# A change to a kernel

A Trainium2 kernel in raw Bass. Each change is traced through the code before it is run; then its result is given, and at the end why.

## The inputs

From the reference program:

~~~python
D_MODEL = 1024
BATCH = 1
SEQ = 512
DEPTH = 2
MLA_HEADS = 8
MLA_NOPE = 64
MLA_ROPE = 32
MLA_V = 64
Q_LORA = 256
KV_LORA = 256
DIFF_HEADS = 4
DIFF_D = 64
D_FF = 4 * D_MODEL
MLA_WIDTH = MLA_HEADS * MLA_V
DIFF_WIDTH = DIFF_HEADS * 2 * DIFF_D
D_MIX = MLA_WIDTH + DIFF_WIDTH
OFF_CQ = 0
OFF_CKV = OFF_CQ + Q_LORA
OFF_KR = OFF_CKV + KV_LORA
OFF_DQ = OFF_KR + MLA_ROPE
OFF_DK = OFF_DQ + DIFF_HEADS * 2 * DIFF_D
OFF_DV = OFF_DK + DIFF_HEADS * 2 * DIFF_D
P_IN = OFF_DV + DIFF_HEADS * 2 * DIFF_D
Q_BLOCK = 128
ROPE_THETA = 10000.0
EPS = 1e-6
SUBLN_EPS = 1e-5
kernel_name = "hybrid_mla_diffattn_alibi_encoder"
_drawn_inputs = setup_inputs
def setup_inputs(seed: int = 0) -> dict:
    key = jax.random.key(seed)
    ks = jax.random.split(key, 18)
    f32 = jnp.float32
    L = DEPTH
    def w(k, shape, fan_in):
        return jax.random.normal(k, shape, f32) * (fan_in ** -0.5)
    def gain(k, shape):
        return 1.0 + 0.01 * jax.random.normal(k, shape, f32)
    return {
        "x": jax.random.normal(ks[0], (BATCH, SEQ, D_MODEL), f32),
        "w_in": w(ks[1], (L, D_MODEL, P_IN), D_MODEL),
        "g_mix": gain(ks[2], (L, D_MODEL)),
        "g_q": gain(ks[3], (L, Q_LORA)),
        "g_kv": gain(ks[4], (L, KV_LORA)),
        "w_uq": w(ks[5], (L, Q_LORA, MLA_HEADS * (MLA_NOPE + MLA_ROPE)), Q_LORA),
        "w_ukv": w(ks[6], (L, KV_LORA, MLA_HEADS * (MLA_NOPE + MLA_V)), KV_LORA),
        "lam_q1": 0.1 * jax.random.normal(ks[7], (L, DIFF_D), f32),
        "lam_k1": 0.1 * jax.random.normal(ks[8], (L, DIFF_D), f32),
        "lam_q2": 0.1 * jax.random.normal(ks[9], (L, DIFF_D), f32),
        "lam_k2": 0.1 * jax.random.normal(ks[10], (L, DIFF_D), f32),
        "g_sub": gain(ks[11], (L, 2 * DIFF_D)),
        "w_out": w(ks[12], (L, D_MIX, D_MODEL), D_MIX),
        "g_mlp": gain(ks[13], (L, D_MODEL)),
        "w_up": w(ks[14], (L, D_MODEL, D_FF), D_MODEL),
        "w_down": w(ks[15], (L, D_FF, D_MODEL), D_FF),
        "g_final": gain(ks[16], (D_MODEL,)),
    }
def setup_inputs(seed=0):
    import zlib
    import numpy as np
    out = dict(_drawn_inputs(seed))
    spreads = {}
    factors = {'g_mix': 5.301,
     'g_q': 8.0,
     'g_kv': 8.0,
     'lam_q2': 4.606,
     'g_sub': 26.975,
     'g_mlp': 5.051,
     'g_final': 32.244}
    for name, (base, spread) in spreads.items():
        noise = np.random.default_rng([zlib.crc32(name.encode()), seed]).standard_normal(out[name].shape)
        drawn = base * np.exp(spread * noise) if base else spread * noise
        out[name] = __import__('jax').numpy.asarray(drawn.astype(out[name].dtype))
    for name, factor in factors.items():
        out[name] = (out[name] * factor).astype(out[name].dtype)
    return out
~~~

## The kernel

This version passes the check below. Parts that the changes do not touch are left out, as marked.

~~~python
import math
from contextlib import ExitStack
import concourse.bass as bass
from concourse import mybir
F32 = mybir.dt.float32
F32R = mybir.dt.float32r
ALU = mybir.AluOpType
ACT = mybir.ActivationFunctionType
AX_X = mybir.AxisListType.X
P = 128
SEQ, D_MODEL, DEPTH = 512, 1024, 2
KD = D_MODEL // P
TT = SEQ // P
MLA_HEADS, NOPE, ROPE, MLA_V = 8, 64, 32, 64
LORA = 256
KC = LORA // P
DIFF_HEADS, DIFF_D = 4, 64
D_FF = 4 * D_MODEL
QK = NOPE + ROPE
DIFF_W = DIFF_HEADS * 2 * DIFF_D
# ... lines 21 to 25 left out
EPS, SUBLN_EPS = 1e-6, 1e-5
# ... lines 27 to 38 left out
G_KV = G_Q + DEPTH * KC
G_SUB = G_KV + DEPTH * KC
G_ROWS = G_SUB + DEPTH
SLOPES = [2.0 ** (-8.0 * (h + 1) / DIFF_HEADS) for h in range(DIFF_HEADS)]
DSTEPS = DIFF_HEADS * TT
MSTEPS = MLA_HEADS * TT
STEPS = DSTEPS + MSTEPS
# ... lines 46 to 48 left out
SECOND_USES = HEAD_USES[2:4]
def fillers():
    fill = {n: [] for n in range(STEPS)}
    for g in range(2, DIFF_HEADS):
        n = TT * (g - 2)
        for use in (f"dk{g}", f"dq{g}"):
            fill[n].append((use, range(0, KD // 2)))
            fill[n + 1].append((use, range(KD // 2, KD)))
            n += 2
    for use, n in (("q0", 9), ("v0", 10), ("kp0", 11), ("v1", 13), ("q1", 14), ("v2", 16), ("q2", 17), ("v3", 18)):
        fill[n].append((use, range(KC)))
    for hd in range(MLA_HEADS - 2):
        n = DSTEPS + 1 + TT * hd
        if hd % 2 == 0:
            fill[n + 2].append((f"kp{hd // 2 + 1}", range(KC)))
        if hd:
            fill[n + hd % 2].append((f"q{hd + 2}", range(KC)))
    for j, (a, b) in enumerate(OUTD_STEPS):
        fill[a].append((f"outd{j}", range(0, 2)))
        fill[b].append((f"outd{j}", range(2, TT)))
    return fill
OUTD_STEPS = [(23, 24), (27, 28), (31, 32), (35, 36), (39, 40), (41, 42), (43, 44), (45, 46)]
FILL = fillers()
def ended(n):
    if n == -1:
        return SECOND_USES
    if n not in FILL:
        return []
    return [u for u, part in FILL[n] if part[-1] == {"o": TT, "d": KD}.get(u[0], KC) - 1]
FILL_USES = [u for n in range(STEPS) for u in ended(n)]
LAST_Q = f"q{MLA_HEADS - 1}"
HALVES = list(range(KD // 2, KD)) + list(range(KD // 2))
OUTM_USES = [f"outm{j}" for j in HALVES]
def mlp_order():
    order = [("up", 0)]
    for c in range(CHUNKS):
        if c + 1 < CHUNKS:
            order.append(("up", c + 1))
        order.append(("down", c))
# ... lines 88 to 112 left out
MISC = ["mix_c", "mix_b", "q_c", "q_b", "kv_c", "kv_b"]
for g in range(DIFF_HEADS):
    MISC += [f"pv{g}", f"sub{g}_c", f"sub{g}_b"]
MISC += [f"pv{DIFF_HEADS + h}" for h in range(MLA_HEADS)] + ["mlp_c", "mlp_b"]
MISC_AT = {m: k for k, m in enumerate(MISC)}
# ... lines 118 to 149 left out
    before = [a for a in range(b) if slots[a] == slots[b]]
# ... lines 151 to 154 left out
def trunk(nc, x, w_in, g_mix, g_q, g_kv, w_uq, w_ukv, lam_q1, lam_k1, lam_q2, lam_k2,
          g_sub, w_out, g_mlp, w_up, w_down, g_final, cst, out):
    at_byte = [16512]
    def place(name, shape, dt, at=None):
        size = 4 * int(math.prod(shape[1:]))
        if at is None:
            at = at_byte[0]
            at_byte[0] += -(-size // 32) * 32
        return nc.alloc_sbuf_tensor_at(name, shape, dt, offset=at)
# ... lines 164 to 187 left out
    c_hi = place("c_hi", [P, 2 * KC, SEQ], F32R)
    c_lo = place("c_lo", [P, 2 * KC, SEQ], F32R)
# ... lines 190 to 213 left out
    hid_lo.append(place(f"hid_lo{FC - 1}", [P, SEQ], F32R, at_byte[0] - 2 * kb))
# ... lines 215 to 218 left out
    rc = place("rc", [P, TT], F32)
# ... lines 220 to 224 left out
    lam_r = place("lam_r", [4, 2, DIFF_D], F32, region + 17 * kb)
    lam_s = place("lam_s", [4, 4], F32)
    lam_b = place("lam_b", [P, DEPTH], F32)
    nmx = place("nmx", [P, 6], F32)
    rsum = place("rsum", [P, 6], F32)
    ssq = place("ssq", [P, 2 * TT], F32)
    mean_left = place("mean_left", [P, TT], F32)
    coefs = place("coefs", [P, 6], F32)
    tabq = consts[:, C_TABQ:C_TABQ + SEQ]
    tabk = consts[:, C_TABK:C_TABK + SEQ]
    sign = consts[0:4, C_SIGN:C_SIGN + DEPTH]
    with ExitStack() as ctx:
        bank = [ctx.enter_context(nc.psum_tensor(f"bank{b}", [P, SEQ], F32)) for b in range(8)]
        MISC_BANK, SC_BANKS, TR_BANKS, DV_BANKS = bank[5], bank[2:5], bank[6:8], [bank[2], bank[3], bank[6], bank[7]]
        X_BANKS = [bank[b] for b in (4, 5, 6, 7, 2, 3, 4, 5)]
        Y_BANKS = ([bank[b] for b in (4, 6, 7, 0)], [bank[b] for b in (1, 2, 3, 5)])
        per_layer, counters = {}, []
        def counter(name, per):
            sem = ctx.enter_context(nc.semaphore(name))
            per_layer[id(sem)] = per
            counters.append(sem)
# ... lines 246 to 253 left out
        misc_done, misc_free = counter("misc_done", len(MISC)), counter("misc_free", len(MISC))
        u_hi_made, u_lo_made = counter("u_hi_made", 2 * KD), counter("u_lo_made", 2 * KD)
        sq_ready, ss_acc = counter("sq_ready", 2 * KD + 2 * KC), counter("ss_acc", 2 * KD + 2 * KC)
        pow_done = counter("pow_done", 4 + DIFF_HEADS)
        c_ready, c_hi_made, c_lo_made = (counter(n, 2 * KC) for n in ("c_ready", "c_hi_made", "c_lo_made"))
# ... lines 259 to 264 left out
        sc_done, sc_free = (counter(n, 2 * DSTEPS + MSTEPS) for n in ("sc_done", "sc_free"))
        mx_ready, e_ready = counter("mx_ready", MSTEPS), counter("e_ready", 2 * DSTEPS)
        coef_ready, t1_ready, w_ready = counter("coef_ready", STEPS), counter("t1_ready", DSTEPS), counter("w_ready", DSTEPS)
# ... lines 268 to 290 left out
        def val(sem, l, k):
            return (l + 1) * per_layer[id(sem)] + k
# ... lines 293 to 314 left out
        def block_used(l, b):
# ... lines 316 to 323 left out
            elif name in ("outd", "outm"):
                use = f"{name}{2 * i + 1}"
            elif name.startswith("up"):
                use = f"{name}_{i}"
            elif is_product(b):
                return prod_done, val(prod_done, l, product_at(int(name[4:]), i) + 2)
            elif name.startswith("down"):
# ... lines 331 to 334 left out
                name, i = BLOCKS[b]
                c, k = int(name[4:]), PRODUCTS[i][1]
                return raw_ready(l, c, k) if k in raw_of else (t_made, val(t_made, l, c * 4 + SUMS.index(k) + 1))
            s = STAGE[b]
            return stage_full[s], (l * STAGE.count(s) + STAGE[:b].count(s) + 1) * 16
        def o_tile(n):
            if n < DIFF_HEADS:
                return dq_hi[:, n, :], dq_lo[:, n, :]
            return u_hi[:, n - DIFF_HEADS, :], u_low(n - DIFF_HEADS)
        def d_keys(g):
            if g == DIFF_HEADS - 1:
                return dk_last[:, 0, :], dk_last[:, 1, :]
            return dk_hi[:, g, :], dk_lo[:, g, :]
        def q_tile(hd):
            return q_pack[:, (hd + 1) % 2, 0, :], q_pack[:, (hd + 1) % 2, 1, :]
        def p_slot(i):
            return (i + 2) % 4
        def e_slot(t):
            return e_t[:, t, :] if t < 4 else e_x[:, t - 4, :]
# ... lines 354 to 357 left out
        def cols(tile, base, l, per=1):
            return tile[:, bass.ds(l * per + base, 1)]
# ... lines 360 to 382 left out
        def _(sp):
            def load(l, b):
# ... lines 385 to 390 left out
                elif name == "uq":
                    src = w_uq[l][i * P:(i + 1) * P, :]
                    dst = stage[:, s, 0:MLA_HEADS * QK]
                elif name == "ukv":
                    src = w_ukv[l][i * P:(i + 1) * P, :]
                elif name == "kr":
                    src = w_in[l].rearrange("(k p) m -> p k m", p=P)[:, :, OFF_KR:OFF_DQ]
                    dst = stage[:, s, 0:KD * ROPE].rearrange("p (k m) -> p k m", k=KD)
                elif name in ("outd", "outm"):
# ... lines 400 to 440 left out
            for l in layers(sp):
                for b in LOADED[STAGES if l == 0 else 0:]:
# ... lines 443 to 448 left out
                    if l + 1 == DEPTH and BLOCKS[b] == ("up2", 0):
                        sp.wait_ge(misc_done, val(misc_done, l, MISC_AT["mlp_c"] + 1))
# ... lines 451 to 453 left out
                    if b == OUTD_AT + 1:
# ... lines 455 to 457 left out
                        sp.wait_ge(misc_done, val(misc_done, l, MISC_AT[f"pv{DIFF_HEADS - 1}"] + 1))
# ... lines 459 to 467 left out
        def _(pool):
# ... lines 469 to 472 left out
            nc.gpsimd.affine_select(out=ident[:, :], in_=ident[:, :], compare_op=ALU.not_equal, fill=1.0,
# ... lines 474 to 479 left out
            pool.wait_ge(w_hi_made, val(w_hi_made, 0, 1))
            nc.gpsimd.tensor_copy(w_hi[:, SLOT[1], :], stage[:, STAGE[1], :]).then_inc(w_hi_made, 1)
            def power(l, m, k, dst):
                pool.wait_ge(misc_free, val(misc_free, l, m + 1))
                nc.gpsimd.tensor_tensor(dst[:, :], rc[:, :], mhalf[:, :], ALU.pow).then_inc(pow_done, 1)
            def t1(l, i):
                pool.wait_ge(coef_ready, val(coef_ready, l, i + 1))
# ... lines 487 to 492 stand in the diff
                nc.gpsimd.tensor_scalar(e_t[:, t, :], e_t[:, t, :], coefs[:, t:t + 1], 1.0, ALU.mult, ALU.mult
                                        ).then_inc(p_ready, 1)
            def out_low(l, b):
                pool.wait_ge(w_hi_made, val(w_hi_made, l, b + 1))
                hi, st, _ = block_parts(b)
                nc.gpsimd.tensor_tensor(hi(w_lo, SLOT[b]), st(STAGE[b]), hi(w_hi, SLOT[b]).bitcast(F32),
                                        ALU.subtract).then_inc(w_lo_made["pool"], 1)
            def weight_sum(l, c, k, dst, a, b):
                nc.gpsimd.tensor_tensor(dst[:, :], a[:, :], b[:, :], ALU.subtract).then_inc(t_made, 1)
# ... lines 502 to 505 left out
            def hidden_low(l, c, k, src):
                q = QUADS.index(k)
                pool.wait_ge(qs_hi, val(qs_hi, l, c * 4 + q - 2))
                nc.gpsimd.tensor_tensor(quad_lo[:, q], src, quad_hi[:, q].bitcast(F32), ALU.subtract).then_inc(qs_lo, 1)
# ... lines 510 to 517 left out
            def products(l, c):
# ... lines 519 to 522 left out
                hidden_sum(l, c, "S1", s1[:, :, :], a21(c), a22(c), ALU.add)
                hidden_sum(l, c, "S3", a21(c), a11(c), a21(c), ALU.subtract)
# ... lines 525 to 527 left out
                hidden_sum(l, c, "S2", a11(c), s1[:, :, :], a11(c), ALU.subtract)
                hidden_sum(l, c, "S4", a12(c), a12(c), a11(c), ALU.subtract)
# ... lines 530 to 538 left out
            def query_low(l, hd):
                pool.wait_ge(q_hi_made, val(q_hi_made, l, hd + 1))
                nc.gpsimd.tensor_tensor(q_tile(hd)[1], tmp_y[:, 0, :], q_tile(hd)[0].bitcast(F32), ALU.subtract
                                        ).then_inc(q_lo_made, 1)
            for l in layers(pool):
                power(l, MISC_AT["mix_c"], 0, rs_mix)
                power(l, MISC_AT["q_c"], 1, rs)
                power(l, MISC_AT["kv_c"], 2, rs)
                pool.wait_ge(lam_done, 2)
                for n in range(1, STEPS + 1):
                    if n <= DSTEPS:
                        t1(l, n - 1)
                    else:
                        normalise(l, n - 1 - DSTEPS)
                    for use in ended(n - 2):
# ... lines 554 to 558 left out
                    if r == 0 and 0 <= g < DIFF_HEADS:
                        power(l, MISC_AT[f"sub{g}_c"], 3 + g, rs)
# ... lines 561 to 563 left out
                power(l, MISC_AT["mlp_c"], 3 + DIFF_HEADS, rs)
                for c in range(LAST):
                    products(l, c)
                for k, p in ((2, 2), (1, 3), (3, 4)):
                    pool.wait_ge(prod_read, val(prod_read, l, product_at(LAST - 1, p) + 2))
                    corner = corner_of[k]
                    nc.gpsimd.tensor_tensor(corner, corner, u2[:, :, :], ALU.add).then_inc(u2_added, 1)
# ... lines 571 to 573 left out
            for tt in range(TT):
                pool.wait_ge(mean_made, tt + 1)
                nc.gpsimd.tensor_tensor(rs[:, tt:tt + 1], rc[:, tt:tt + 1], mhalf[:, tt:tt + 1], ALU.pow).then_inc(rs_made, 1)
        @block.scalar
        def _(act):
            act.dma_start(g_rows[G_MIX:G_MIX + DEPTH * KD, :], g_mix.rearrange("l (t p) -> (l t) p", p=P)).then_inc(gm_in, 16)
            for w, r0, n in ((g_mlp, G_MLP, DEPTH * KD), (g_q, G_Q, DEPTH * KC),
                             (g_kv, G_KV, DEPTH * KC), (g_sub, G_SUB, DEPTH)):
# ... lines 582 to 588 left out
                    last = nc.scalar.activation(hi(w_hi, s)[:, :, d:d + n], st(r)[:, :, f:f + n], ACT.Copy)
                last.then_inc(w_hi_made, 1)
            def square(l, n, src):
                act.wait_ge(ss_acc, val(ss_acc, l, n - 1))
                nc.scalar.activation(tmp_s[:, n % 2, :], src, ACT.Square).then_inc(sq_ready, 1)
            def exp_diff(l, e):
                act.wait_ge(sc_free, val(sc_free, l, e + 1))
                t = e % 6
                nc.scalar.activation(e_slot(t), e_slot(t), ACT.Exp, scale=-1.0, bias=nmx[:, t:t + 1],
                                     accum_out=rsum[:, t:t + 1]).then_inc(e_ready, 1)
            def exp_mla(l, i):
                act.wait_ge(mx_ready, val(mx_ready, l, i + 1))
                act.wait_ge(tr_done, val(tr_done, l, DSTEPS + i - 3))
                if i < 4:
                    act.wait_ge(tr_done, val(tr_done, l, DSTEPS - 2 if i < 2 else DSTEPS))
                e = 2 * DSTEPS + i
                t = p_slot(i)
                nc.scalar.activation(e_t[:, t, :], SC_BANKS[e % 3][:, :], ACT.Exp, bias=nmx[:, t:t + 1],
                                     accum_out=rsum[:, t:t + 1]).then_inc(sc_free, 1)
            def hi_pt(l, n):
# ... lines 609 to 612 left out
                if n % TT == (TT // 2 if g > DIFF_HEADS else 0):
                    act.wait_ge(misc_done, val(misc_done, l, MISC_AT[f"pv{g - 1}"] + 1 if g else 0))
# ... lines 615 to 617 left out
            def gen(l, use):
                if use[0] == "d":
                    i = HEAD_USES.index(use)
                    act.wait_ge(*read_out(l, use))
                    nc.scalar.activation(dq_hi[:, i // 2, :] if i % 2 else d_keys(i // 2)[0], tmp_y[:, i % 2, :], ACT.Copy
                                         ).then_inc(d_hi_made, 1)
                    split(l, BLOCK_AT[(use, 0)] + RING)
                elif use[0] == "v":
                    tt = int(use[1:])
                    act.wait_ge(proj_done, val(proj_done, l, USE[use] + 1))
                    nc.scalar.activation(v_pack[:, tt, :, 0, :], bank[BANK[use]].rearrange("p (h c) -> p h c", h=MLA_HEADS),
                                         ACT.Copy).then_inc(v_hi_made, 1)
                elif use[0] == "k":
                    j = int(use[2:])
                    act.wait_ge(proj_done, val(proj_done, l, USE[use] + 1))
                    act.wait_ge(sc_done, val(sc_done, l, 2 * DSTEPS + TT * (2 * j - 2) if j else 2 * (DSTEPS - TT)))
                    if j == 1:
                        act.wait_ge(misc_done, val(misc_done, l, MISC_AT[f"pv{DIFF_HEADS - 1}"] + 1))
                    for p in range(2):
                        nc.scalar.activation(k_pack[0:NOPE, 2 * (j % 2) + p, 0, :],
                                             bank[BANK[use]][p * NOPE:(p + 1) * NOPE, :], ACT.Copy
                                             ).then_inc(k_hi_made, 1)
                elif use[0] == "q":
                    hd = int(use[1:])
                    act.wait_ge(*read_out(l, use))
                    act.wait_ge(sc_done, val(sc_done, l, 2 * DSTEPS + TT * (hd - 1) if hd else 2 * (DSTEPS - TT)))
                    nc.scalar.activation(q_tile(hd)[0], tmp_y[:, 0, :], ACT.Copy).then_inc(q_hi_made, 1)
            def pv_out(l, g):
                act.wait_ge(misc_done, val(misc_done, l, MISC_AT[f"pv{g}"] + 1))
                if g < DIFF_HEADS:
                    act.wait_ge(o_lo_made, val(o_lo_made, l, g))
                    nc.scalar.activation(tmp_s[:, 0, :], MISC_BANK[:, :], ACT.Copy)
                    nc.scalar.activation(tmp_s[:, 1, :], MISC_BANK[:, :], ACT.Square).then_inc(misc_free, 1)
                else:
                    act.wait_ge(misc_free, val(misc_free, l, MISC_AT[f"pv{g}"]))
                    nc.scalar.activation(tmp_s[0:MLA_V, 1, :], MISC_BANK[MLA_V:P, :], ACT.Copy).then_inc(o_half, 1)
            def o_split(l, n, t):
                if n < DIFF_HEADS:
                    act.wait_ge(misc_free, val(misc_free, l, MISC_AT[f"sub{n}_b"] + 1))
                else:
                    act.wait_ge(misc_free, val(misc_free, l, MISC_AT[f"pv{2 * n - DIFF_HEADS + 1}"] + 1))
# ... lines 659 to 699 left out
            for l in layers(act):
# ... lines 701 to 703 left out
                for k, use in enumerate(LATENT_USES):
# ... lines 705 to 710 left out
                    elif use != "ckv1":
# ... lines 712 to 725 left out
                                         ).then_inc(dv_hi_made, 1)
                for use in FIRST_USES:
                    gen(l, use)
                for n in range(STEPS + 5):
                    read_pt, pt_first = 3 <= n < STEPS + 3, n <= DSTEPS + 2 and (n - 3) % TT == TT - 1
                    if read_pt and pt_first:
                        hi_pt(l, n - 3)
                    if read_pt and not pt_first:
                        hi_pt(l, n - 3)
                    if n < DSTEPS:
                        exp_diff(l, 2 * n)
                        exp_diff(l, 2 * n + 1)
                    elif n < STEPS:
                        exp_mla(l, n - DSTEPS)
                    g, r = divmod(n - 7, TT)
                    if r == 0 and 0 <= g < DIFF_HEADS + MLA_HEADS:
                        pv_out(l, g)
                    if n == DSTEPS - 4:
                        act.wait_ge(kr_ready, val(kr_ready, l, 2))
                        act.wait_ge(sc_done, val(sc_done, l, 2 * (DSTEPS - TT)))
                        nc.scalar.activation(k_pack[NOPE:P, 0, 0, :], krf[NOPE:P, :], ACT.Copy).then_inc(krb_hi_made, 1)
                    for use in ended(n - 1):
                        gen(l, use)
                    if r == 3 and 0 <= g < DIFF_HEADS:
                        o_split(l, g, o_tile(g))
                    if r == 2 and g >= DIFF_HEADS and (g - DIFF_HEADS) % 2 == 1:
                        hd = g - DIFF_HEADS
                        if hd < MLA_HEADS:
                            o_split(l, DIFF_HEADS + hd // 2, o_tile(DIFF_HEADS + hd // 2))
                    if n in OUT_SPLITS:
                        split(l, OUT_SPLITS[n])
                o_split(l, KD - 1, o_tile(KD - 1))
                for k, j in enumerate(HALVES):
# ... lines 759 to 761 left out
                    if k >= KD // 2:
                        square(l, KD + 2 * KC + k - KD // 2, h[:, HALVES[k - KD // 2], :])
                    else:
                        nc.scalar.activation(u_hi[:, j, :], h[:, j, :], ACT.Copy, scale=cols(g_cols, G_MLP + j, l, KD)
                                             ).then_inc(u_hi_made, 1)
                for j in HALVES[KD // 2:]:
                    act.wait_ge(proj_done, val(proj_done, l, USE[OUTM_USES[-1]] + 1))
                    nc.scalar.activation(u_hi[:, j, :], h[:, j, :], ACT.Copy, scale=cols(g_cols, G_MLP + j, l, KD)
                                         ).then_inc(u_hi_made, 1)
                for k in range(KD // 2, KD):
                    square(l, KD + 2 * KC + k, h[:, HALVES[k], :])
# ... lines 773 to 780 left out
                def square_sum(g):
                    d, tt = divmod(g, TT)
                    act.wait_ge(rows_added, g + 1)
                    nc.scalar.activation(h[:, g, :], acc[:, tt, d * SEQ:(d + 1) * SEQ], ACT.Square,
                                         accum_out=ssq[:, g:g + 1]).then_inc(sq_summed, 1)
# ... lines 786 to 803 left out
                for kind, c in mlp_order():
# ... lines 805 to 812 left out
                    for i in range(FC if kind == "up" or c == LAST else NP):
# ... lines 814 to 829 left out
                        elif kind == "down" and c == LAST:
# ... lines 831 to 836 left out
        def _(dve):
# ... lines 838 to 842 left out
            def split(l, b):
# ... lines 844 to 848 left out
                for d, f, n in parts:
                    dst = (hi(w_hi, s)[:, :, 2 * ROPE + d:2 * ROPE + d + n] if BLOCKS[b][0] == "kr"
                           else hi(w_lo, s)[:, :, d:d + n])
                    last = nc.vector.tensor_tensor(dst, st(r)[:, :, f:f + n],
                                                   hi(w_hi, s)[:, :, d:d + n].bitcast(F32), ALU.subtract)
                last.then_inc(w_lo_made["dve"], 1)
            def add_square(l, n, first):
# ... lines 856 to 858 left out
                else:
                    dve.wait_ge(ss_acc, val(ss_acc, l, n))
                    nc.vector.tensor_tensor(ss[:, :], ss[:, :], tmp_s[:, n % 2, :], ALU.add).then_inc(ss_acc, 1)
            def stat_col(l, m, count, eps):
                dve.wait_ge(misc_done, val(misc_done, l, m + 1))
                nc.vector.tensor_scalar(rc[:, :], MISC_BANK[:, 0:TT], 1.0 / count, eps, ALU.mult, ALU.add
                                        ).then_inc(misc_free, 1)
            def stat_row(l, m, dst):
                dve.wait_ge(misc_done, val(misc_done, l, m + 1))
                nc.vector.tensor_copy(dst, MISC_BANK[:, :]).then_inc(misc_free, 1)
                dve.wait_ge(misc_free, val(misc_free, l, m + 1))
            def ttr(l, e):
                i, m = divmod(e, 2)
                hd, qt = divmod(i, TT)
                dve.wait_ge(sc_done, val(sc_done, l, e + 1))
                dve.wait_ge(tr_done, val(tr_done, l, i - 2 if i >= 3 else 0))
                off = C_NEGD + (TT - 1 - qt) * P
                nc.vector.tensor_tensor_reduce(e_slot(e % 6), SC_BANKS[e % 3][:, :], consts[:, off:off + SEQ],
                                               -SLOPES[hd], 3.0e38, ALU.add, ALU.min, nmx[:, e % 6:e % 6 + 1]
                                               ).then_inc(sc_free, 1)
            def coef(l, i):
# ... lines 880 to 891 stand in the diff
                nc.vector.tensor_reduce(nmx[:, p_slot(i):p_slot(i) + 1], SC_BANKS[e % 3][:, :], AX_X, ALU.max, negate=True
                                        ).then_inc(mx_ready, 1)
            def inverse_sum(l, i):
                dve.wait_ge(sc_free, val(sc_free, l, 2 * DSTEPS + i + 1))
                t = p_slot(i)
                nc.vector.reciprocal(coefs[:, t:t + 1], rsum[:, t:t + 1]).then_inc(coef_ready, 1)
            def lo_pt(l, n):
# ... lines 899 to 901 left out
                nc.vector.tensor_tensor(piece(pt_lo), TR_BANKS[n % 2].rearrange("p (k c) -> p k c", k=TT),
                                        piece(pt_hi).bitcast(F32), ALU.subtract).then_inc(pt_lo_made, 1)
            def gen(l, use):
                b = bank[BANK[use]]
                dve.wait_ge(proj_done, val(proj_done, l, USE[use] + 1))
                if use[0] == "d":
                    i = HEAD_USES.index(use)
                    dve.wait_ge(d_lo_made, val(d_lo_made, l, max(0, i - 1)))
                    if i % 2 == 0:
                        nc.vector.tensor_tensor(tmp_y[:, 0, :], b[:, :], rb[:, :], ALU.mult).then_inc(freed(use), 1)
                    else:
                        c = DIFF_D ** -0.5 / SLOPES[i // 2]
                        nc.vector.scalar_tensor_tensor(out=tmp_y[:, 1, :], in0=b[:, :], scalar=c, in1=rb[:, :],
                                                       op0=ALU.mult, op1=ALU.mult).then_inc(freed(use), 1)
                elif use[0] == "o":
                    j = int(use[4:])
                    dve.wait_ge(sq_ready, val(sq_ready, l, j + 1))
                    nc.vector.tensor_tensor(h[:, j, :], h[:, j, :], b[:, :], ALU.add).then_inc(freed(use), 1)
                elif use[0] == "q":
                    dve.wait_ge(d_lo_made, val(d_lo_made, l, 2 * DIFF_HEADS))
                    dve.wait_ge(q_lo_made, val(q_lo_made, l, int(use[1:])))
                    nc.vector.tensor_tensor(tmp_y[:, 0, :], b[:, :], tabq, ALU.mult).then_inc(freed(use), 1)
            def gen_low(l, use):
                b = bank[BANK[use]]
                if use[0] == "d":
                    i = HEAD_USES.index(use)
                    hi, lo = (dq_hi[:, i // 2, :], dq_lo[:, i // 2, :]) if i % 2 else d_keys(i // 2)
                    dve.wait_ge(d_hi_made, val(d_hi_made, l, i + 1))
                    nc.vector.tensor_tensor(lo, tmp_y[:, i % 2, :], hi.bitcast(F32), ALU.subtract).then_inc(d_lo_made, 1)
                    split(l, BLOCK_AT[(use, 0)] + RING)
                elif use[0] == "v":
                    tt = int(use[1:])
                    dve.wait_ge(v_hi_made, val(v_hi_made, l, tt + 1))
                    nc.vector.tensor_tensor(v_pack[:, tt, :, 1, :], b.rearrange("p (h c) -> p h c", h=MLA_HEADS),
                                            v_pack[:, tt, :, 0, :].bitcast(F32), ALU.subtract).then_inc(freed(use), 1)
                elif use[0] == "k":
                    j = int(use[2:])
                    for p in range(2):
                        dve.wait_ge(k_hi_made, val(k_hi_made, l, 2 * j + p + 1))
                        s = 2 * (j % 2) + p
                        last = nc.vector.tensor_tensor(k_pack[0:NOPE, s, 1, :], b[p * NOPE:(p + 1) * NOPE, :],
                                                       k_pack[0:NOPE, s, 0, :].bitcast(F32), ALU.subtract)
                    last.then_inc(freed(use), 1)
# ... lines 945 to 948 left out
            def pv_out(l, g):
                hd = g - DIFF_HEADS
                p = (hd % 2) * MLA_V
                dve.wait_ge(o_half, val(o_half, l, hd + 1))
                dve.wait_ge(o_lo_made, val(o_lo_made, l, DIFF_HEADS + hd // 2))
                nc.vector.tensor_tensor(tmp_s[p:p + MLA_V, 0, :], MISC_BANK[0:MLA_V, :], tmp_s[0:MLA_V, 1, :], ALU.add
                                        ).then_inc(misc_free, 1)
# ... lines 956 to 1000 left out
            for l in layers(dve):
# ... lines 1002 to 1006 left out
                for k, use in enumerate(LATENT_USES):
                    b = bank[BANK[use]]
                    dve.wait_ge(proj_done, val(proj_done, l, USE[use] + 1))
                    if use != "kr":
                        nc.vector.tensor_tensor(e_t[:, k, :], b[:, :], rb[:, :], ALU.mult).then_inc(freed(use), 1)
# ... lines 1012 to 1014 left out
                    else:
# ... lines 1016 to 1027 left out
                        nc.vector.tensor_tensor(krf[NOPE:QK, :], krf[0:ROPE, :], ck[0:ROPE, :], ALU.add
                                                ).then_inc(kr_ready, 1)
                        nc.vector.tensor_tensor(krf[QK:P, :], krf[0:ROPE, :], ck[0:ROPE, :], ALU.add
# ... lines 1031 to 1033 left out
                for b in range(TT):
                    split(l, BLOCK_AT[("dv", b)] + RING)
                    if b == 0:
                        stat_col(l, MISC_AT["q_c"], LORA, EPS)
                        add_square(l, KD + 2, True)
                        add_square(l, KD + 3, False)
                    if b == 1:
                        stat_row(l, MISC_AT["q_b"], rb_c[:, :])
                        for t in range(KC):
                            nc.vector.scalar_tensor_tensor(out=e_t[:, t, :], in0=e_t[:, t, :],
                                                           scalar=cols(g_cols, G_Q + t, l, KC), in1=rb_c[:, :],
                                                           op0=ALU.mult, op1=ALU.mult).then_inc(c_ready, 1)
                    if b == 2:
                        stat_col(l, MISC_AT["kv_c"], LORA, EPS)
                        for t in range(KC):
                            dve.wait_ge(c_hi_made, val(c_hi_made, l, t + 1))
                            nc.vector.tensor_tensor(c_lo[:, t, :], e_t[:, t, :], c_hi[:, t, :].bitcast(F32), ALU.subtract
                                                    ).then_inc(c_lo_made, 1)
                stat_row(l, MISC_AT["kv_b"], rb_c[:, :])
                for t in range(KC, 2 * KC):
                    nc.vector.scalar_tensor_tensor(out=e_t[:, t, :], in0=e_t[:, t, :],
                                                   scalar=cols(g_cols, G_KV + t - KC, l, KC), in1=rb_c[:, :],
                                                   op0=ALU.mult, op1=ALU.mult).then_inc(c_ready, 1)
                for t in range(KC, 2 * KC):
                    dve.wait_ge(c_hi_made, val(c_hi_made, l, t + 1))
                    nc.vector.tensor_tensor(c_lo[:, t, :], e_t[:, t, :], c_hi[:, t, :].bitcast(F32), ALU.subtract
                                            ).then_inc(c_lo_made, 1)
                for tt in range(TT):
                    dve.wait_ge(dv_hi_made, val(dv_hi_made, l, tt + 1))
                    nc.vector.scalar_tensor_tensor(out=dv_lo[:, tt, :], in0=DV_BANKS[tt][:, :], scalar=rs_mix[:, tt:tt + 1],
                                                   in1=dv_hi[:, tt, :].bitcast(F32), op0=ALU.mult, op1=ALU.subtract
                                                   ).then_inc(dv_lo_made, 1)
                for use in FIRST_USES:
                    gen(l, use)
                    gen_low(l, use)
                if l == 0:
                    dve.wait_ge(lam_m, 2)
                    nc.vector.tensor_tensor(lam_b[:, :], bank[7][:, 0:DEPTH], consts[:, C_INIT:C_INIT + DEPTH], ALU.add
                                            ).then_inc(lam_done, 1)
                    nc.vector.tensor_tensor(gsl[:, :], g_cols[:, G_SUB:G_SUB + DEPTH], consts[:, C_GSC:C_GSC + DEPTH], ALU.mult
                                            ).then_inc(lam_done, 1)
                    dve.wait_ge(lam_done, 2)
                for n in range(STEPS + 5):
                    read_pt, pt_first = 3 <= n < STEPS + 3, n <= DSTEPS + 2 and (n - 3) % TT == TT - 1
                    if read_pt and pt_first:
                        lo_pt(l, n - 3)
                    if 0 < n <= DSTEPS:
                        coef(l, n - 1)
                    if n < DSTEPS:
# ... lines 1083 to 1089 stand in the diff
                        if n < STEPS:
                            row_max(l, n - DSTEPS)
                    g, r = divmod(n - 8, TT)
                    if r == 0 and DIFF_HEADS <= g < DIFF_HEADS + MLA_HEADS - 1:
# ... lines 1094 to 1101 stand in the diff
                        o_low(l, g, o_tile(g))
                    if n == DSTEPS - 4:
                        dve.wait_ge(krb_hi_made, val(krb_hi_made, l, 1))
                        nc.vector.tensor_tensor(k_pack[NOPE:P, 0, 1, :], krf[NOPE:P, :],
                                                k_pack[NOPE:P, 0, 0, :].bitcast(F32), ALU.subtract
                                                ).then_inc(krb_lo_made, 1)
                    for use in ended(n - 2):
                        if use[0] != "o":
                            gen_low(l, use)
                    for use in ended(n - 1):
                        if use[0] not in "vk":
                            gen(l, use)
                    if r == 1 and 0 <= g < DIFF_HEADS:
                        dve.wait_ge(misc_done, val(misc_done, l, MISC_AT[f"sub{g}_b"] + 1))
                        nc.vector.scalar_tensor_tensor(out=tmp_s[:, 0, :], in0=tmp_s[:, 0, :], scalar=cols(gsl, 0, l),
                                                       in1=MISC_BANK[:, :], op0=ALU.mult, op1=ALU.mult
                                                       ).then_inc(misc_free, 1)
                    if r == 1 and g >= DIFF_HEADS and (g - DIFF_HEADS) % 2 == 1 and g < DIFF_HEADS + MLA_HEADS - 1:
                        hd = g - DIFF_HEADS
                        o_low(l, DIFF_HEADS + hd // 2, o_tile(DIFF_HEADS + hd // 2))
                pv_out(l, DIFF_HEADS + MLA_HEADS - 1)
                o_low(l, KD - 1, o_tile(KD - 1))
                for k, j in enumerate(HALVES):
# ... lines 1125 to 1129 left out
                    nc.vector.tensor_tensor(h[:, j, :], h[:, j, :], bank[BANK[use]][:, :], ALU.add).then_inc(freed(use), 1)
                    if k % 2:
                        split(l, OUTM_AT + k // 2 + RING)
                    if k >= KD // 2:
                        add_square(l, KD + 2 * KC + k - KD // 2, k == KD // 2)
                for k in range(KD // 2, KD):
                    stream_low(l, k, HALVES[k])
                for k in range(KD // 2, KD):
                    add_square(l, KD + 2 * KC + k, False)
                stat_col(l, MISC_AT["mlp_c"], D_MODEL, EPS)
                stat_row(l, MISC_AT["mlp_b"], rb[:, :])
                def row(g):
# ... lines 1142 to 1148 left out
                    nc.vector.tensor_tensor(part, part, bank[ROW_BANKS[g]][:, :], ALU.add).then_inc(rows_added, 1)
                    dve.wait_ge(rows_added, g + 1)
                    nc.vector.tensor_tensor(yout[:, tt, d * SEQ:(d + 1) * SEQ], part, g_out[:, d * SEQ:(d + 1) * SEQ], ALU.mult
                                            ).then_inc(yg_made, 1)
                    dve.wait_ge(sq_summed, g + 1)
                    if d == 0:
                        nc.vector.tensor_scalar(mean_left[:, tt:tt + 1], ssq[:, g:g + 1], 1.0 / D_MODEL, EPS, ALU.mult, ALU.add
# ... lines 1156 to 1158 left out
                    nc.vector.scalar_tensor_tensor(out=rc[:, tt:tt + 1], in0=ssq[:, g:g + 1], scalar=1.0 / D_MODEL,
                                                   in1=mean_left[:, tt:tt + 1], op0=ALU.mult, op1=ALU.add).then_inc(mean_made, 1)
                    if tt:
                        scale_right(tt - 1)
                def scale_right(tt):
                    dve.wait_ge(rs_made, tt + 1)
                    dve.wait_ge(yg_made, TT + tt + 1)
                    nc.vector.tensor_scalar(yout[:, tt, SEQ:], yout[:, tt, SEQ:], rs[:, tt:tt + 1], None, ALU.mult).then_inc(y_right, 1)
                def quads_low(c):
                    dve.wait_ge(qa_hi, val(qa_hi, l, 2 * c + 1))
                    nc.vector.tensor_tensor(quad_lo[:, 0:2].rearrange("p a k t -> p (a k) t"), raw[:, c % 2, :, 0:half],
                                            quad_hi[:, 0:2].rearrange("p a k t -> p (a k) t").bitcast(F32), ALU.subtract
# ... lines 1171 to 1192 left out
                for kind, c in mlp_order():
                    if kind == "up" and c > 1:
                        quads_low(c - 1)
                    for i in range(FC if kind == "up" or c == LAST else NP):
# ... lines 1197 to 1228 left out
                        if kind == "up" and c == LAST:
                            dve.wait_ge(hid_f, val(hid_f, l, c * FC + i + 1))
                            nc.vector.tensor_tensor(hid_lo[i][:, :], tmp_y[:, i % 2, :], hid_hi[:, i, :].bitcast(F32),
                                                    ALU.subtract).then_inc(hid_lo_made, 1)
# ... lines 1233 to 1235 left out
        def _(pe):
# ... lines 1237 to 1246 left out
            def stat_c(l, m, src=None):
                pe.wait_ge(misc_free, val(misc_free, l, m))
# ... lines 1249 to 1252 left out
                mm.then_inc(misc_done, 1)
            def stat_b(l, m, k):
                pe.wait_ge(pow_done, val(pow_done, l, k + 1))
                pe.wait_ge(misc_free, val(misc_free, l, m))
# ... lines 1257 to 1259 left out
                mm.then_inc(misc_done, 1)
            def score_pair(l, n):
                hd, qt = divmod(n, TT)
                if qt == 0:
                    pe.wait_ge(d_lo_made, val(d_lo_made, l, 2 * hd + 2))
# ... lines 1265 to 1274 left out
            def scores(l, n):
                hd, qt = divmod(n - DSTEPS, TT)
                e = DSTEPS + n
                if qt == 0:
                    pe.wait_ge(q_lo_made, val(q_lo_made, l, hd + 1))
                    pe.wait_ge(krb_lo_made, val(krb_lo_made, l, 1))
                    pe.wait_ge(krb_copied, val(krb_copied, l, 16 if hd < 2 else 48))
                    pe.wait_ge(*read_out(l, f"kp{hd // 2}"))
                pe.wait_ge(sc_free, val(sc_free, l, e - 2))
                three(SC_BANKS[e % 3][:, :],
                      [(tuple(q[:, qt * P:(qt + 1) * P] for q in q_tile(hd)),
                        (k_pack[:, hd % 4, 0, :], k_pack[:, hd % 4, 1, :]))], True, True).then_inc(sc_done, 1)
            def turn(l, n):
                t = 2 * (n % 3) if n < DSTEPS else p_slot(n - DSTEPS)
                if n < DSTEPS:
                    pe.wait_ge(w_ready, val(w_ready, l, n + 1))
                else:
                    pe.wait_ge(p_ready, val(p_ready, l, n - DSTEPS + 1))
# ... lines 1293 to 1297 left out
            def values(l, g):
                m = MISC_AT[f"pv{g}"]
                pe.wait_ge(pt_lo_made, val(pt_lo_made, l, TT * (g + 1)))
                pe.wait_ge(misc_free, val(misc_free, l, m))
                if g < DIFF_HEADS:
                    c = slice(g * 2 * DIFF_D, (g + 1) * 2 * DIFF_D)
                    three(MISC_BANK[:, :], [((dv_hi[:, kt, c], dv_lo[:, kt, c]), (pt_hi[:, kt, :], pt_lo[:, kt, :]))
                                            for kt in range(TT)], True, True).then_inc(misc_done, 1)
                    return
                half_values(l, g, 1)
            def half_values(l, g, half):
                m = MISC_AT[f"pv{g}"]
                hd = g - DIFF_HEADS
                pe.wait_ge(pt_lo_made, val(pt_lo_made, l, TT * g + 2 * (half + 1)))
                pe.wait_ge(misc_free, val(misc_free, l, m))
# ... lines 1313 to 1320 left out
                mm.then_inc(misc_done if half else pv_half, 1)
# ... lines 1322 to 1415 left out
            for l in layers(pe):
# ... lines 1417 to 1474 left out
                for n in range(STEPS + 1):
# ... lines 1476 to 1480 left out
                    for use, part in FILL.get(n, []):
# ... lines 1482 to 1485 left out
                        else:
                            if use == "q0":
                                pe.wait_ge(c_lo_made, val(c_lo_made, l, 2 * KC))
# ... lines 1489 to 1505 left out
                pe.wait_ge(sc_free, val(sc_free, l, 2 * DSTEPS + MSTEPS))
# ... lines 1507 to 1533 left out
                pe.wait_ge(ss_acc, val(ss_acc, l, 2 * KD + 2 * KC))
# ... lines 1535 to 1538 left out
                def product(l, c, p):
# ... lines 1540 to 1549 left out
                    if n == 2:
                        pe.wait_ge(misc_free, val(misc_free, l, MISC_AT["mlp_b"] + 1))
# ... lines 1552 to 1580 left out
                def h_turn(g):
# ... lines 1582 to 1586 left out
                    else:
                        pe.wait_ge(misc_free, val(misc_free, l, MISC_AT["mlp_b"] + 1))
# ... lines 1589 to 1653 left out
def kernel(**inputs):
# ... lines 1655 to 1659 left out
    for name in _INS:
        a = np.ascontiguousarray(inputs[name])
        arrays[f"in_{name}"] = a
        args.append(nc.dram_tensor(f"in_{name}", a.shape, mybir.dt.from_np(a.dtype), kind="ExternalInput").ap())
    c = shape_constants(np)
    arrays["in_cst"] = c
    args.append(nc.dram_tensor("in_cst", c.shape, F32, kind="ExternalInput").ap())
    args.append(nc.dram_tensor("out_0", (1, SEQ, D_MODEL), F32, kind="ExternalOutput").ap())
# ... lines 1668 to 1670 left out
~~~

## The check

Each version is built for the chip and then run in the instruction-level simulator with its race detector on. The run must end, and the outputs must be finite and agree with the reference within bounds. A version can fail by a data race, a semaphore race, a deadlock, NaN or inf, wrong values, a read of memory that it has not written, or a refusal by the build. The simulator fills memory that was never written with NaN and refuses most reads of bytes that still belong to an earlier tile. The race detector takes semaphore waits and drains, with what follows from them, as order. Queue order serves between TensorE's matmuls and transposes, except in the row-tile case below; on another engine it does not order a compute instruction's write after an earlier compute instruction's read, whatever the distance. It also counts as data races, when nothing orders them, two engines on one PSUM bank and 32-partition quadrant, reads included; two matmuls from different row tiles of one tiling mode into one bank and quadrant; and two Pool instructions in which different Q7 cores both read or both write the same 16 partitions, the cores being counted from each operand's start partition. A wait on an engine's compute instruction covers its earlier compute instructions. Most reads of SBUF or PSUM bytes last written under another tensor's name are refused, padding included.

## Change 1, to the kernel above

~~~diff
--- before.py
+++ after.py
@@ -487,6 +487,9 @@
                 t = 2 * (i % 3) + 1
                 nc.gpsimd.tensor_scalar(e_slot(t), e_slot(t), coefs[:, t:t + 1], cols(lam_b, 0, l), ALU.mult, ALU.mult
                                         ).then_inc(t1_ready, 1)
+                pool.wait_ge(t1_ready, val(t1_ready, l, i + 1))
+                nc.gpsimd.scalar_tensor_tensor(out=e_slot(t - 1), in0=e_slot(t - 1), scalar=coefs[:, t - 1:t],
+                                               in1=e_slot(t), op0=ALU.mult, op1=ALU.subtract).then_inc(w_ready, 1)
             def normalise(l, i):
                 pool.wait_ge(coef_ready, val(coef_ready, l, DSTEPS + i + 1))
                 t = p_slot(i)
@@ -880,12 +883,6 @@
                 t = 2 * (i % 3)
                 dve.wait_ge(e_ready, val(e_ready, l, 2 * i + 2))
                 nc.vector.reciprocal(coefs[:, t:t + 2], rsum[:, t:t + 2]).then_inc(coef_ready, 1)
-            def weights(l, i):
-                t = 2 * (i % 3)
-                dve.wait_ge(t1_ready, val(t1_ready, l, i + 1))
-                nc.vector.scalar_tensor_tensor(out=e_slot(t), in0=e_slot(t), scalar=coefs[:, t:t + 1],
-                                               in1=e_slot(t + 1), op0=ALU.mult, op1=ALU.subtract
-                                               ).then_inc(w_ready, 1)
             def row_max(l, i):
                 e = 2 * DSTEPS + i
                 dve.wait_ge(sc_done, val(sc_done, l, e + 1))
@@ -1083,7 +1080,6 @@
                         ttr(l, 2 * n)
                         ttr(l, 2 * n + 1)
                     elif n == DSTEPS:
-                        weights(l, n - 1)
                         row_max(l, 0)
                     elif n <= STEPS:
                         inverse_sum(l, n - 1 - DSTEPS)
@@ -1094,8 +1090,6 @@
                         pv_out(l, g)
                     if r == 0 and 0 <= g < DIFF_HEADS:
                         stat_col(l, MISC_AT[f"sub{g}_c"], 2 * DIFF_D, SUBLN_EPS)
-                    if 0 < n < DSTEPS:
-                        weights(l, n - 1)
                     if read_pt and not pt_first:
                         lo_pt(l, n - 3)
                     if r == 3 and 0 <= g < DIFF_HEADS:
~~~

### Trace

1. The hunks in order.
- Pool `t1`: adds a wait on its own `t1_ready`, then a `scalar_tensor_tensor` over `e_slot(t - 1)`, `coefs[:, t - 1:t]` and `e_slot(t)`, incrementing `w_ready`.
- DVE: the definition of `weights` goes, with its `t1_ready` wait and `w_ready` increment.
- DVE at `n == DSTEPS`: the call `weights(l, n - 1)` goes.
- DVE at `0 < n < DSTEPS`: the other call goes.

2. Constants: DSTEPS = 16, MSTEPS = 32, STEPS = 48. Pool calls `t1(l, n - 1)` for n = 1..16, so i = 0..15. That gives 16 `w_ready` increments per layer, against `counter(..., DSTEPS)`. The removed calls gave n = 1..15 plus n = 16, also 16. The counts agree.

3. Do the indices agree? In `t1`, t = 2*(i % 3) + 1.
- i = 0: t = 1, in0 and out are slot 0, scalar is coefs 0:1, in1 is slot 1.
- i = 7: t = 3, slots 2 and 3.
- i = 15: t = 1, slots 0 and 1 again.

The old code had even t, `coefs[:, t:t + 1]` and `e_slot(t + 1)`. The formula e0*c0 - t1 is unchanged, and `turn` reads even `t = 2 * (n % 3)`. Values hold.

4. Are the inputs complete when Pool reads them? Slot t is written by the Pool instruction just before. The Trainium skill's GPSIMD reference says consecutive Pool instructions are no barrier between cores. The added `pool.wait_ge(t1_ready, val(t1_ready, l, i + 1))` closes this. Slot t-1 comes from `exp_diff(2i)`. `coef` waits `e_ready` 2i+2 and then increments `coef_ready` to i+1, which `t1` waits for. Both coefs columns come from that same reciprocal.

5. Could DVE overwrite a slot that Pool still reads, now that its `t1_ready` wait is gone? `ttr` for step i waits `tr_done` i-2. At i = 3 that is 1: turn 0 is done, and turn 0 waited `w_ready` 1. At i = 15 it is 13, so turn 12 and its Pool weights are done. Slots repeat every 3 steps, so the chain Pool to PE to DVE covers both slots. At i = 0..2 of the next layer, `val(tr_done, l, 0)` covers the previous layer.

6. coefs: `coef(3)` rewrites columns 0:2, which Pool read for step 0. It runs after `ttr(6)` and `ttr(7)`, which waited as in step 5. `exp_diff` also waits `sc_free` from those, so its in-place write follows the Pool reads.

7. The MLA changeover. `p_slot(0)` = 2 and `p_slot(1)` = 3, last used by step 13; `exp_mla` waits `tr_done` 14, which includes turn 13. `p_slot(2)` = 0 and `p_slot(3)` = 1 belong to step 15; the wait is `tr_done` 16. `inverse_sum` rewrites coefs only after `sc_free` from that exp. `row_max(0)` touches nmx alone, which the new instruction does not read; its old reader `exp_diff` is covered by `coef`'s `e_ready` wait. Step 14 uses slots 4 and 5 in `e_x`; its placement is left out, so later aliases cannot be traced.

8. Pool against Pool: does `t1(3)` write slot 1 while step 0's subtraction reads it? Its `coef_ready` 4 follows `ttr(6)`, hence turn 0 and `w_ready` 1. `normalise(0)` on slot 2 waits `coef_ready` 17, behind exp and `tr_done` 14. Both are ordered. All operands start at partition 0, so cores keep their own sixteen partitions.

9. Does anything else lean on the removed DVE wait? `stat_col` rewrites rc, read by Pool `power`; `pow_done`, then `stat_b`, then the DVE wait for `sub{g}_b` order it. `gen` for q waits `q_lo_made` for tmp_y. The `w_lo` reuse guards in `split` are left out.

10. A cycle? Pool adds a wait only on its own preceding instruction. `turn(i)` needs `w_ready` i+1, which needs `coef(i)`; before the change it needed `t1(i)` and so the same `coef(i)`. The sequencer handles the new wait while the engine finishes the tensor_scalar. No new cross-engine edge closes a loop.

11. Is the instruction legal on Pool? Every operand is SBUF F32 with a [P, 1] scalar; nothing is in PSUM. Quadrants are equal. The printed Pool code uses `tensor_scalar` with a pointer scalar and `tensor_tensor`, but no `scalar_tensor_tensor`. The Trainium skill does not say whether that form is accepted on GpSimd, so a refusal remains open. The pages warn of port contention and slower two-input work, which cost time only.

12. No ordering or value fault follows from the printed lines. The riskiest access is DVE's rewrite of an e slot after Pool's new read, closed by `dve.wait_ge(tr_done, val(tr_done, l, i - 2 if i >= 3 else 0))` behind `w_ready`. The forecast is a pass, with a build refusal of the Pool form as the main residual risk.

Verdict before the run: it passes the check (chance of passing: 66 in 100).

### Result

The version was refused by the build.

~~~text
ValueError: I-769: Engine Pool is invalid for TensorScalarPtr instruction. Must be DVE. A scalar_tensor_tensor runs only on the Vector engine (DVE), and the compiler refuses the program. Use nc.vector.scalar_tensor_tensor
  line 1662, in kernel: trunk(nc, *args)
  line 467, in trunk: @block.gpsimd
  line 553, in _: t1(l, n - 1)
  line 491, in t1: nc.gpsimd.scalar_tensor_tensor(out=e_slot(t - 1), in0=e_slot(t - 1), scalar=coefs[:, t - 1:t],
~~~

## Trying a fix

Step 11 left this refusal open; I-769 settles it: Pool is invalid for TensorScalarPtr, and `scalar_tensor_tensor` must run on DVE. Line 1662 enters `trunk`, 467 is the Pool block, 553 the call `t1(l, n - 1)`, 491 the instruction added by the change. A repair that leaves the weights on Pool can form e0*c0 - t1 from the printed Pool forms: `tensor_scalar` as in `normalise`, and `tensor_tensor` with `ALU.subtract`. Scaling the even slot before the existing `tensor_scalar` lets the one `t1_ready` wait cover both products, with no extra count. Returning the instruction to DVE would undo the change. No other printed Pool line uses the refused form.

~~~diff
--- before.py
+++ after.py
@@ -486,9 +486,9 @@
                 pool.wait_ge(coef_ready, val(coef_ready, l, i + 1))
                 t = 2 * (i % 3) + 1
+                nc.gpsimd.tensor_scalar(e_slot(t - 1), e_slot(t - 1), coefs[:, t - 1:t], 1.0, ALU.mult, ALU.mult)
                 nc.gpsimd.tensor_scalar(e_slot(t), e_slot(t), coefs[:, t:t + 1], cols(lam_b, 0, l), ALU.mult, ALU.mult
                                         ).then_inc(t1_ready, 1)
                 pool.wait_ge(t1_ready, val(t1_ready, l, i + 1))
-                nc.gpsimd.scalar_tensor_tensor(out=e_slot(t - 1), in0=e_slot(t - 1), scalar=coefs[:, t - 1:t],
-                                               in1=e_slot(t), op0=ALU.mult, op1=ALU.subtract).then_inc(w_ready, 1)
+                nc.gpsimd.tensor_tensor(e_slot(t - 1), e_slot(t - 1), e_slot(t), ALU.subtract).then_inc(w_ready, 1)
             def normalise(l, i):
                 pool.wait_ge(coef_ready, val(coef_ready, l, DSTEPS + i + 1))
~~~

Both Pool forms already stand in the passing kernel, so the refusal should go. The `t1_ready` wait covers the earlier scaling too, so the subtraction reads finished slots. Each layer keeps 16 increments of `t1_ready` and of `w_ready`, and no tile is added. The remaining risk is an alias of `e_x` or a guard in a left-out line that leaned on the removed DVE wait; the printed chains through `tr_done` make that small. Chance of passing: 88 in 100.

The patched version passed the check.

The pass confirms that Pool accepts the two replacement forms and that the removed DVE wait was not needed by any order the simulator checks, left-out lines included; the patched version was not run on a chip. The patch cures the fault for the check and keeps the weights on Pool. It gives up the fused form: Pool issues three tensor instructions per step instead of two. No second place needed mending.

## Why change 1 failed

A `scalar_tensor_tensor` runs only on the Vector engine. The rule comes from the message, and it applies to the instruction form itself: no slot, semaphore value or schedule can lift it. Before the change these lines were protected because `weights` issued the form through `nc.vector`, while Pool's `t1` held only a `tensor_scalar`.

On a chip. The build refuses this version, so no program exists and nothing reaches a chip.

The trace in hindsight. Step 11 went wrong in its weighing. It noted that the printed Pool code has "no `scalar_tensor_tensor`", yet only left a refusal open, and step 12 ranked it as a residual risk under a forecast of a pass. Operands in SBUF with equal quadrants bear only on whether the operands are legal; whether the engine accepts the instruction is a separate question.

The printed code gave a warning: every printed `scalar_tensor_tensor` of the passing kernel is `nc.vector.scalar_tensor_tensor`, and the removed `weights` sat on DVE although its companion `t1` sat on Pool. That is evidence rather than proof.

Steps 2, 5, 7 and 8 hold: 16 increments of `w_ready`, the `tr_done` chain behind DVE's rewrites, the changeover to the MLA slots, and Pool's own order. The refused build did not test them; the patched version relies on the same counts and chains, and it passed.

To carry over. When a change moves an instruction to another engine, check first that the engine accepts that exact instruction form, before tracing any order; `scalar_tensor_tensor` is refused on Pool, while the printed `tensor_tensor` and `tensor_scalar` forms are accepted there.
